# A change to a kernel

A Trainium2 kernel in raw Bass. Each change is traced through the code before it is run; then its result is given, and at the end why.

## The inputs

From the reference program:

~~~python
D_MODEL = 1024
BATCH = 1
SEQ = 2048
DEPTH = 1
CHUNK = 64
Q_BLOCK = 128
EPS = 1e-6
MLA_HEADS = 8
MLA_NOPE = 64
MLA_ROPE = 32
MLA_V = 64
MLA_QK = MLA_NOPE + MLA_ROPE
Q_LORA = 768
KV_LORA = 256
ROPE_THETA = 10000.0
MLA_WIDTH = MLA_HEADS * MLA_V
HG_HEADS = 8
HG_DK = 64
HG_DV = 64
HG_KEY_WIDTH = HG_HEADS * HG_DK
HG_WIDTH = HG_HEADS * HG_DV
HG_BLOCK = 32
N_BRANCH = 2
IN_SPLITS = (Q_LORA, KV_LORA, MLA_ROPE, MLA_WIDTH,
             HG_KEY_WIDTH, HG_KEY_WIDTH, HG_WIDTH, HG_WIDTH,
             N_BRANCH * D_MODEL)
D_IN = sum(IN_SPLITS)
kernel_name = "hybrid_mla_hgrn2_gated_merge"
_drawn_inputs = setup_inputs
def setup_inputs(seed: int = 0) -> dict:
    key = jax.random.key(seed)
    ks = jax.random.split(key, 14)
    def nrm(k, shape, fan_in):
        return jax.random.normal(k, shape, jnp.float32) * (fan_in ** -0.5)
    def gain(k, shape):
        return 1.0 + 0.02 * jax.random.normal(k, shape, jnp.float32)
    return {
        "x": jax.random.normal(ks[0], (BATCH, SEQ, D_MODEL), jnp.float32),
        "g_pre": gain(ks[1], (DEPTH, D_MODEL)),
        "w_in": nrm(ks[2], (DEPTH, D_MODEL, D_IN), D_MODEL),
        "b_gate": 0.01 * jax.random.normal(ks[3], (DEPTH, N_BRANCH * D_MODEL), jnp.float32),
        "g_q": gain(ks[4], (DEPTH, Q_LORA)),
        "w_uq": nrm(ks[5], (DEPTH, Q_LORA, MLA_HEADS * MLA_QK), Q_LORA),
        "g_kv": gain(ks[6], (DEPTH, KV_LORA)),
        "w_ukv": nrm(ks[7], (DEPTH, KV_LORA, MLA_HEADS * (MLA_NOPE + MLA_V)), KV_LORA),
        "lb_logits": 0.1 * jax.random.normal(ks[8], (DEPTH + 1, HG_KEY_WIDTH), jnp.float32),
        "g_hgrn": gain(ks[9], (DEPTH, HG_DV)),
        "w_branch_a": nrm(ks[10], (DEPTH, MLA_WIDTH, D_MODEL), MLA_WIDTH),
        "w_branch_b": nrm(ks[11], (DEPTH, HG_WIDTH, D_MODEL), HG_WIDTH),
        "w_out": nrm(ks[12], (DEPTH, D_MODEL, D_MODEL), D_MODEL),
        "g_post": gain(ks[13], (DEPTH, D_MODEL)),
    }
def setup_inputs(seed=0):
    import zlib
    import numpy as np
    out = dict(_drawn_inputs(seed))
    spreads = {}
    factors = {'b_gate': 8.0, 'g_q': 8.0, 'g_kv': 8.0, 'g_hgrn': 3.768, 'g_post': 3.88}
    for name, (base, spread) in spreads.items():
        noise = np.random.default_rng([zlib.crc32(name.encode()), seed]).standard_normal(out[name].shape)
        drawn = base * np.exp(spread * noise) if base else spread * noise
        out[name] = __import__('jax').numpy.asarray(drawn.astype(out[name].dtype))
    for name, factor in factors.items():
        out[name] = (out[name] * factor).astype(out[name].dtype)
    return out
~~~

## The kernel

This version passes the check below. Parts that the changes do not touch are left out, as marked.

~~~python
import numpy as np
import concourse.bass as bass
from concourse import mybir
from contextlib import ExitStack
F32 = mybir.dt.float32
F32R = mybir.dt.float32r
ALU = mybir.AluOpType
ACT = mybir.ActivationFunctionType
AX = mybir.AxisListType
ds = bass.ds
P = 128
S = 2048
# ... lines 13 to 15 left out
BLK = 512
NB = S // BLK
TPB = BLK // P
EPS = 1e-6
HEADS = 8
NOPE, ROPE, VD = 64, 32, 64
QK = NOPE + ROPE
Q_LORA, KV_LORA = 768, 256
KQ, KKV = Q_LORA // P, KV_LORA // P
# ... lines 25 to 30 left out
PAIRS = HEADS // 2
# ... lines 32 to 42 left out
N_LORA = KQ + KKV
T_HQ = N_LORA
T_HF = T_HQ + KW
T_PE = T_HF + KW
# ... lines 47 to 49 left out
def three_products(pe, out, a, b, first, last):
    (a_hi, a_lo), (b_hi, b_lo) = a, b
    pe.matmul(out, a_hi, b_hi, start=first, stop=False)
    pe.matmul(out, a_hi, b_lo, start=False, stop=False)
    return pe.matmul(out, a_lo, b_hi, start=False, stop=last)
# ... lines 55 to 62 left out
        def sb(name, shape, dt=F32):
            return ctx.enter_context(nc.sbuf_tensor(name, shape, dt))
        def sem(name):
            sems.append(nc.alloc_semaphore(name))
            return sems[-1]
# ... lines 68 to 75 left out
        gain = sb("gain", [P, KD])
# ... lines 77 to 80 left out
        bank = ctx.enter_context(nc.psum_tensor("bankA", [P, 8, BLK], F32))
        const_in = sem("const_in")
# ... lines 83 to 86 left out
        std_ready = sem("std_ready")
# ... lines 88 to 94 left out
        w_ready = sem("w_ready")
# ... lines 96 to 98 left out
        stored = [sem(f"stored{i}") for i in range(4)]
# ... lines 100 to 390 left out
        def sb(name, shape, dt=F32):
            return ctx.enter_context(nc.sbuf_tensor("shared_" + name, shape, dt))
# ... lines 393 to 397 left out
        self.gain = sb("gain", [P, VD])
# ... lines 399 to 411 left out
def merge_logits_and_recurrence(nc, hT_hi, hT_lo, shared, w_in, projT, hgTok, oB):
# ... lines 413 to 418 left out
    with ExitStack() as ctx:
        def sb(name, shape, dt=F32):
            return ctx.enter_context(nc.sbuf_tensor("d_" + name, shape, dt))
        def sem(name):
            sems.append(nc.alloc_semaphore("d_" + name))
            return sems[-1]
# ... lines 425 to 446 left out
        ident, causal, bias, gain, lb, span = shared.ident, shared.causal, shared.bias, shared.gain, shared.lb, shared.span
        inside = sb("inside", [P, BLK], mybir.dt.bfloat16)
        eps = sb("eps", [P, 1])
        bank = ctx.enter_context(nc.psum_tensor("bankD", [P, 8, BLK], F32))
# ... lines 451 to 458 left out
        prod_done = sem("prod_done")
        logits_out = sem("logits_out")
        stored = [sem("stored0"), sem("stored1")]
# ... lines 462 to 465 left out
        k_ready = sem("k_ready")
# ... lines 467 to 512 left out
        with nc.Block() as block:
# ... lines 514 to 562 left out
                def split_weights(n):
                    for half in range(2):
                        ks = slice(half * KD // 2, (half + 1) * KD // 2)
                        pool.wait_ge(w_hi_done, n * 2 + (half + 1))
                        pool.tensor_tensor(w_lo[:, ks], w_raw[:, ks], w_hi[:, ks].bitcast(F32), ALU.subtract)\
                            .then_inc(w_split, 1)
# ... lines 569 to 669 left out
            def _(dve):
                dve.sem_inc(ki_lo, 1)
                def round_weights(n, half):
                    if half == 0:
                        dve.wait_ge(w_arrived, n * 16 + 16)
                        dve.wait_ge(half_used, n + 1)
                    else:
                        dve.wait_ge(prod_done, n * NB + NB)
                    ks = slice(half * KD // 2, (half + 1) * KD // 2)
                    dve.tensor_copy(w_hi[:, ks], w_raw[:, ks]).then_inc(w_hi_done, 1)
# ... lines 680 to 706 left out
                def unit(pair, blk, n, more):
# ... lines 708 to 752 left out
                    dve.tensor_tensor(o_lo[:], o_sum[:], o_sum[:], ALU.mult).then_inc(sq_ready, 1)
# ... lines 754 to 756 left out
                    dve.tensor_tensor(o_sum[:].rearrange("p h t n -> p (h t) n"), o_sum[:].rearrange("p h t n -> p (h t) n"),
                                      rms[:].unsqueeze(2).to_broadcast([P, 2 * TPB, VD]), ALU.mult).then_inc(normed, 1)
                    dve.wait_ge(normed, n + 1)
                    dve.wait_ge(o_stored, n * 16 + 16)
                    dve.tensor_tensor(o_out[:].rearrange("p t h n -> p h t n"), o_sum[:],
                                      gain[:].unsqueeze(1).unsqueeze(1).to_broadcast([P, 2, TPB, VD]), ALU.mult).then_inc(o_ready, 1)
# ... lines 763 to 774 left out
            def _(pe):
# ... lines 776 to 786 left out
                def turn_k(n):
                    pe.wait_ge(kd_ready, n + 1)
                    pe.wait_ge(o_sum_ready, n * 2 + 2)
                    for t in range(TPB):
                        cols = slice(t * P, (t + 1) * P)
                        last = pe.transpose(bank[:, B_TURN[0], cols], e[:, cols], ident[:])
                    last.then_inc(ket_turned, 1)
                def updates(n):
                    pe.wait_ge(ket_lo, n + 1)
                    pe.wait_ge(v_in, n * 16 + 16)
                    for t in range(TPB):
                        for i, (of_k, of_v) in enumerate(((0, slice(0, VD)), (0, slice(VD, 2 * VD)), (1, slice(0, VD)))):
                            for c in range(CPT):
                                rows = HALVES[c]
# ... lines 801 to 804 left out
                def within_blocks(n):
                    pe.wait_ge(a_lo, n * 2 + 2)
                    for t in range(TPB):
                        cols = slice(t * P, (t + 1) * P)
# ... lines 809 to 823 left out
                def turn_outputs(n, hh):
                    pe.wait_ge(o_fm_ready, n * 2 + (hh + 1))
                    for t in range(TPB):
                        cols = slice(t * P, (t + 1) * P)
                        last = pe.transpose(bank[:, B_TURN[hh], cols], o_fm[:, cols], ident[:])
                    last.then_inc(o_turned, 1)
                pe.sem_inc(prod_done, 4)
# ... lines 831 to 834 left out
                with pe.Fori(0, UNITS) as n:
                    for g in range(NB * KD):
# ... lines 837 to 853 left out
                        cols = slice(j * BLK, (j + 1) * BLK)
                        last = three_products(pe, bank[:, j % 2], (w_hi[:, k], w_lo[:, k]),
                                              (hT_hi[:, k, cols], hT_lo[:, k, cols]), k == 0, k == KD - 1)
                        if k == KD - 1:
                            last.then_inc(prod_done, 1)
                        elif j == NB - 1 and k == KD // 2 - 1:
                            last.then_inc(half_used, 1)
# ... lines 861 to 873 stand in the diff
    with ExitStack() as ctx:
        def sb(name, shape, dt=F32):
            return ctx.enter_context(nc.sbuf_tensor("b_" + name, shape, dt))
        def sem(name):
            sems.append(nc.alloc_semaphore("b_" + name))
            return sems[-1]
        c_hi = sb("c_hi", [P, 2, N_LORA, BLK], F32R)
        c_lo = sb("c_lo", [P, 2, N_LORA, BLK], F32R)
        wq_hi = sb("wq_hi", [P, KQ, X_END], F32R)
        wq_lo = sb("wq_lo", [P, KQ, X_END], F32R)
        wk_hi = sb("wk_hi", [P, KKV, W], F32R)
        wk_lo = sb("wk_lo", [P, KKV, W], F32R)
        wv_hi = sb("wv_hi", [P, KKV, W], F32R)
        wv_lo = sb("wv_lo", [P, KKV, W], F32R)
        wq_raw = sb("wq_raw", [P, KQ, HEADS * QK])
        wkv_raw = sb("wkv_raw", [P, KKV, HEADS * P])
        out = sb("out", [P, OUTS, 2, BLK], F32R)
        turned = sb("turned", [P, TURNED, BLK])
        cross = sb("cross", [P, 2, BLK])
        cos_sin = sb("cos_sin", [P, 2, BLK])
        cs_q = sb("cs_q", [P, 2, BLK])
# ... lines 895 to 903 stand in the diff
        eps = sb("eps", [P, 1])
        std = sb("std", [P, 2, TT])
        rstd = sb("rstd", [P, 2, TT])
        bank = ctx.enter_context(nc.psum_tensor("bankB", [P, 8, BLK], F32))
        const_in = sem("const_in")
        const_set = sem("const_set")
        wkv_in = sem("wkv_in")
        wq_in = sem("wq_in")
        w_hi_ready = sem("w_hi_ready")
        w_ready = sem("w_ready")
        c_in = [[sem(f"c_in{u}_{g}") for g in range(2)] for u in range(2)]
        cs_in = sem("cs_in")
        k_in = sem("k_in")
# ... lines 917 to 923 stand in the diff
        spread_done = sem("spread_done")
        rs_ready = sem("rs_ready")
        cs_ready = sem("cs_ready")
        prod_done = sem("prod_done")
        turned_ready = sem("turned_ready")
        cross_ready = sem("cross_ready")
        out_hi = sem("out_hi")
        out_lo = sem("out_lo")
        v_hi = sem("v_hi")
# ... lines 933 to 942 stand in the diff
        wq_v = wq_raw[:].rearrange("p k (h n) -> p k h n", n=QK)
        def per_head(ap, n):
            return ap.rearrange("p (h n) -> p h n", n=n)
        KV_PARTS = [(hi[:, k], lo[:, k], wkv_v[:, k, :, n0:n0 + NOPE], NOPE, KQ + k)
                    for hi, lo, n0 in ((wk_hi, wk_lo, 0), (wv_hi, wv_lo, NOPE)) for k in range(KKV)]
# ... lines 948 to 956 stand in the diff
                def load_c(blk, g):
                    first, end = TILES[g][0], TILES[g][-1] + 1
                    sp.dma_start(c_lo[:, blk % 2, first:end].bitcast(F32),
                                 projT[first:end, :, block_cols(blk)].rearrange("k p n -> p k n")).then_inc(c_in[blk % 2][g], 16)
                def load_cs(blk):
                    for part, row in ((0, NOPE), (1, QK + HALF_ROPE)):
# ... lines 963 to 1067 stand in the diff
                        if n >= 2:
# ... lines 1069 to 1126 stand in the diff
                def split_weights(m):
                    hi, lo, raw, n, k = W_PARTS[m]
# ... lines 1129 to 1175 stand in the diff
                    dve.wait_ge(prod_done, e1 + 1)
                    turn_free(u1)
                    dve.tensor_tensor(y1, x1, cs_q[:, 0], ALU.mult).then_inc(cross_ready, 1)
                    dve.tensor_tensor(cross[:, 1], x1, cs_q[:, 1], ALU.mult).then_inc(cross_ready, 1)
                    dve.wait_ge(prod_done, e2 + 1)
                    dve.tensor_tensor(cross[:, 0], x2, cs_q[:, 1], ALU.mult).then_inc(cross_ready, 1)
                    turn_free(u2)
                    dve.tensor_tensor(y2, x2, cs_q[:, 0], ALU.mult).then_inc(cross_ready, 1)
# ... lines 1184 to 1230 stand in the diff
                    for t in range(TPB):
                        at = blk * TPB + t
                        last = pe.matmul(bank[:, B_SPREAD, t * P:(t + 1) * P], rstd[:, g, at:at + 1].to_broadcast([P, P]), ident[:],
# ... lines 1234 to 1281 stand in the diff
def attention_schedule():
    def tiles(*blocks):
        return [(b, j) for b in blocks for j in range(TPB * (b + 1))]
    def dealt(some, n):
        return [some[i * len(some) // n:(i + 1) * len(some) // n] for i in range(n)]
    steps = [[LED + r, some, None, None] for r, some in enumerate(dealt(tiles(0, 1), TPB) + dealt(tiles(2), TPB))]
    steps += [[r, some, None, None] for r, some in enumerate(dealt(tiles(3), LED))]
# ... lines 1289 to 1295 left out
def attention(nc, qnT, qpT, knT, kpT, vTok, ident_d, oA):
# ... lines 1297 to 1300 left out
    TILE_AT, TILES = {}, 0
# ... lines 1302 to 1308 left out
    for _, tiles, _, o_block in STEPS:
        for tile in tiles:
            TURN_AT[tile], TILE_AT[tile] = TURNS, TILES
# ... lines 1312 to 1328 left out
    def width(i, c):
        return BLK if c < i // TPB else (i % TPB + 1) * P
    sems = []
    with ExitStack() as ctx:
        def sb(name, shape, dt=F32):
            return ctx.enter_context(nc.sbuf_tensor(name, shape, dt))
        def sem(name):
            sems.append(nc.alloc_semaphore("c_" + name))
            return sems[-1]
# ... lines 1338 to 1341 left out
        RING = 6
# ... lines 1343 to 1354 left out
        sums = sb("sums", [P, NB, TPB, 2])
        total = sb("total", [P, TPB])
        inv = sb("inv", [P, TPB])
        scores = ctx.enter_context(nc.psum_tensor("scores", [P, 4, BLK], F32))
        turn = ctx.enter_context(nc.psum_tensor("turn", [P, 3, BLK], F32))
        o_acc = ctx.enter_context(nc.psum_tensor("o_acc", [P, BLK], F32))
        const_in = sem("const_in")
# ... lines 1362 to 1384 left out
        with nc.Block() as block:
            @block.sync
            def _(sp):
                sp.dma_start(ident[:], ident_d).then_inc(const_in, 16)
                for u in range(2):
                    for part in range(2):
                        sp.dma_start(k_sb[PE_ROWS, u, part].bitcast(F32), kpT[part]).then_inc(kp_in, 16)
# ... lines 1392 to 1618 left out
def merge_and_output(nc, x, oA, oB, gateTok, projT, w_branch_a, w_branch_b, w_out, g_post, ident_d, result):
    sems = []
    with ExitStack() as ctx:
        def sb(name, shape, dt=F32):
            return ctx.enter_context(nc.sbuf_tensor("e_" + name, shape, dt))
        def sem(name):
            sems.append(nc.alloc_semaphore("e_" + name))
            return sems[-1]
# ... lines 1627 to 1632 left out
        with nc.sbuf_tensor("e_first_in", [P, 2 * TPB, 2, BLK], F32) as first_in:
# ... lines 1634 to 1644 left out
        gain = sb("gain", [P, D])
# ... lines 1646 to 1650 left out
        bank = ctx.enter_context(nc.psum_tensor("bankE", [P, 8, BLK], F32))
        B_TURN = 4
        const_in = sem("const_in")
# ... lines 1654 to 1678 left out
        std_ready = sem("std_ready")
# ... lines 1680 to 1682 left out
        stored = [sem("stored0"), sem("stored1")]
        PAIRS_PB = KD + TPB
        Q = 2 * TPB
# ... lines 1686 to 1749 left out
                def split_weights(n, u):
                    pool.wait_ge(wb_rounded, n + 1)
                    pool.tensor_tensor(wb_lo[:, u], wb_raw[:, u], wb_hi[:, u].bitcast(F32), ALU.subtract).then_inc(wb_ready, 1)
# ... lines 1753 to 1778 left out
                def round_weights(blk, m):
                    blk, m = blk + m // KD, m % KD
                    act.wait_ge(wb_in[m % 2], blk * (16 * KD) + (m // 2 + 1) * 32)
                    act.wait_ge(pair_done, blk * PAIRS_PB + (m + 5 if m >= 2 else m + 5 - TPB))
                    act.activation(wb_hi[:, m % 2], wb_raw[:, m % 2], ACT.Copy).then_inc(wb_rounded, 1)
# ... lines 1784 to 1938 left out
    projT = scratch("projT", N_FM, P, S)
    gateTok = scratch("gateTok", 2, TT, P, W)
    hgTok = scratch("hgTok", TT, P, 2 * W)
    qnT = scratch("qnT", PAIRS, 2, P, S)
    qpT = scratch("qpT", 2, 2, P, S)
    knT = scratch("knT", PAIRS, 2, P, S)
    kpT = scratch("kpT", 2, ROPE, S)
    vTok = scratch("vTok", HEADS, P, TT, P)
# ... lines 1947 to 1985 left out
~~~

## The check

Each version is built for the chip and then run in the instruction-level simulator with its race detector on. The run must end, and the outputs must be finite and agree with the reference within bounds. A version can fail by a data race, a semaphore race, a deadlock, NaN or inf, wrong values, a read of memory that it has not written, or a refusal by the build. The simulator fills memory that was never written with NaN and refuses most reads of bytes that still belong to an earlier tile.

## Change 1, to the kernel above

~~~diff
--- before.py
+++ after.py
@@ -861,13 +861,16 @@
     clear_semaphores(nc, sems)
 PE_ROWS, ROT_ROWS = slice(NOPE, QK), slice(QK, P)
 def latent_projections(nc, projT, g_q, g_kv, w_uq, w_ukv, rope_d, ident_d, qnT, qpT, knT, kpT, vTok):
-    K_AT, V_AT, N_AT, X_AT, EV = 0, PAIRS, PAIRS + TPB, 2 * PAIRS + TPB, 2 * PAIRS + TPB + 2
-    TU = EV - TPB
+    V_AT, KV_EV = PAIRS, PAIRS + TPB
+    X_AT, Q_EV = PAIRS, PAIRS + 2
+    Q_FIRST, E_END = NB * KV_EV, NB * (KV_EV + Q_EV)
     RING, OUTS, TURNED = 6, 4, 3
     B_SPREAD, B_SUMS = 6, 7
     HALF_ROPE = ROPE // 2
     X1, X2, X_END = W, W + P, W + 2 * P
     KV, Q = 0, 1
+    NORMS = ((KV, 0), (KV, 1), (KV, 2), (Q, 0), (KV, 3), (Q, 1), (Q, 2), (Q, 3))
+    NORM_AT = {norm: n for n, norm in enumerate(NORMS)}
     TILES = (tuple(range(KQ, N_LORA)), tuple(range(KQ)))
     N_WKV, N_WQ = 2 * KKV, 3 * KQ
     sems = []
@@ -895,9 +898,10 @@
         rs = sb("rs", [P, 2, BLK])
         sq = sb("sq", [P, 2, BLK])
         acc = sb("acc", [P, 2, BLK])
-        k_x = sb("k_x", [HALF_ROPE, 2, BLK])
-        k_t = sb("k_t", [HALF_ROPE, 2, BLK])
-        k_out = sb("k_out", [HALF_ROPE, 2, 2, BLK], F32R)
+        k_x = sb("k_x", [NB * HALF_ROPE, 2, BLK])
+        k_cs = sb("k_cs", [NB * HALF_ROPE, 2, BLK])
+        k_t = sb("k_t", [NB * HALF_ROPE, 2, BLK])
+        k_out = sb("k_out", [NB * HALF_ROPE, 2, BLK], F32R)
         ident = sb("ident", [P, P])
         ones = sb("ones", [P, 1])
         gain = sb("gain", [P, N_LORA])
@@ -917,7 +921,7 @@
         sq_ready = sem("sq_ready")
         sq_added = sem("sq_added")
         c_hi_ready = sem("c_hi_ready")
-        c_ready = sem("c_ready")
+        c_ready = [sem("ckv_ready"), sem("cq_ready")]
         sums_done = sem("sums_done")
         std_ready = sem("std_ready")
         rstd_ready = sem("rstd_ready")
@@ -933,10 +937,14 @@
         v_lo = sem("v_lo")
         stored = [sem(f"stored{i}") for i in range(OUTS)]
         k_step = sem("k_step")
-        k_ready = sem("k_ready")
+        k_turned = sem("k_turned")
+        k_hi = sem("k_hi")
+        k_lo = sem("k_lo")
         k_stored = sem("k_stored")
-        def turn_use(blk, i):
-            return blk * TU + (i if i < V_AT else i - TPB)
+        def number(g, blk, i):
+            return blk * KV_EV + i if g == KV else Q_FIRST + blk * Q_EV + i
+        def turn_use(g, blk, i):
+            return blk * PAIRS + i if g == KV else NB * PAIRS + blk * Q_EV + i
         def block_cols(blk):
             return slice(blk * BLK, (blk + 1) * BLK)
         wkv_v = wkv_raw[:].rearrange("p k (h n) -> p k h n", n=P)
@@ -948,9 +956,36 @@
         Q_PARTS = [(wq_hi[:, k, to:to + HEADS * n], wq_lo[:, k, to:to + HEADS * n], wq_v[:, k, :, of:of + n], n, k)
                    for k in range(KQ) for to, of, n in ((0, 0, NOPE), (X1, NOPE, HALF_ROPE), (X2, NOPE + HALF_ROPE, HALF_ROPE))]
         W_PARTS = KV_PARTS + Q_PARTS
-        def prepared_at(blk):
-            return {2 + m: [m] for m in range(N_LORA)} if blk else {6 + m: [m] for m in range(N_LORA)}
-        ORDER = [(KV, t) for t in TILES[KV]] + [(Q, t) for t in TILES[Q]]
+        PREPARED = [(KV, 0, 0), (KV, 0, 1)]
+        BESIDE = {}
+        def beside(g, blk, i, *jobs):
+            BESIDE[g, blk, i] = jobs
+            PREPARED.extend(job[1:] for job in jobs if job[0] == "c")
+        beside(KV, 0, 2, ("c", KV, 1, 0))
+        beside(KV, 0, 3, ("c", KV, 1, 1))
+        for i in range(4):
+            beside(KV, 0, 4 + i, ("w", 2 * i), ("w", 2 * i + 1))
+        for i in range(2):
+            beside(KV, 1, i, ("w", 8 + 2 * i), ("w", 9 + 2 * i))
+        beside(KV, 1, 2, ("c", KV, 2, 0))
+        beside(KV, 1, 3, ("c", KV, 2, 1))
+        for i in range(4):
+            beside(KV, 1, 4 + i, ("c", Q, 0, i))
+        for i in range(2):
+            beside(KV, 2, i, ("c", Q, 0, 4 + i))
+        beside(KV, 2, 2, ("c", KV, 3, 0))
+        beside(KV, 2, 3, ("c", KV, 3, 1))
+        for i in range(3):
+            beside(KV, 2, 4 + i, ("w", 12 + 2 * i), ("w", 13 + 2 * i))
+        for i in range(KQ):
+            beside(KV, 3, 1 + i, ("c", Q, 1, i))
+        for blk in (1, 2):
+            beside(Q, blk, 0, ("c", Q, blk + 1, 0), ("c", Q, blk + 1, 1))
+            for i in range(4):
+                beside(Q, blk, 1 + i, ("c", Q, blk + 1, 2 + i))
+        PREPARED_AT = {c: n for n, c in enumerate(PREPARED)}
+        BLOCKS = [(KV, blk) for blk in range(NB)] + [(Q, blk) for blk in range(NB)]
+        EVICTIONS = (KV_EV, Q_EV)
         with nc.Block() as block:
             @block.sync
             def _(sp):
@@ -963,105 +998,96 @@
                         for h in range(HEADS):
                             sp.dma_start(cos_sin[h * HALF_ROPE:(h + 1) * HALF_ROPE, part],
                                          rope_d[row:row + HALF_ROPE, block_cols(blk)]).then_inc(cs_in, 16)
-                def load_k(blk):
+                def load_k():
+                    for blk in range(NB):
+                        to, cols = slice(blk * HALF_ROPE, (blk + 1) * HALF_ROPE), block_cols(blk)
+                        for part, row in ((0, NOPE), (1, QK + HALF_ROPE)):
+                            rows = slice(NOPE + part * HALF_ROPE, NOPE + (part + 1) * HALF_ROPE)
+                            sp.dma_start(k_x[to, part], projT[T_PE, rows, cols]).then_inc(k_in, 16)
+                            sp.dma_start(k_cs[to, part], rope_d[row:row + HALF_ROPE, cols]).then_inc(k_in, 16)
+                def store_k(y):
+                    sp.wait_ge(k_lo, y + 1)
+                    for blk in range(NB):
+                        for part in range(2):
+                            sp.dma_start(kpT[part, y * HALF_ROPE:(y + 1) * HALF_ROPE, block_cols(blk)],
+                                         k_out[blk * HALF_ROPE:(blk + 1) * HALF_ROPE, part].bitcast(F32)).then_inc(k_stored, 16)
+                def store(g, blk, i):
+                    e, cols = number(g, blk, i), block_cols(blk)
+                    if g == KV and i >= V_AT:
+                        sp.wait_ge(v_lo, blk * TPB + i - V_AT + 1)
+                    else:
+                        sp.wait_ge(out_lo, turn_use(g, blk, i) + 1)
                     for part in range(2):
-                        rows = slice(NOPE + part * HALF_ROPE, NOPE + (part + 1) * HALF_ROPE)
-                        sp.dma_start(k_x[:, part], projT[T_PE, rows, block_cols(blk)]).then_inc(k_in, 16)
+                        src = out[:, e % OUTS, part].bitcast(F32)
+                        if g == KV and i < V_AT:
+                            dma = sp.dma_start(knT[i, part, :, cols], src)
+                        elif g == KV:
+                            dma = sp.dma_start(vTok[part * 4:(part + 1) * 4, :, blk * TPB + i - V_AT, :].rearrange("h p n -> p h n"),
+                                               src.rearrange("p (h n) -> p h n", n=2 * VD))
+                        elif i < X_AT:
+                            dma = sp.dma_start(qnT[i, part, :, cols], src)
+                        else:
+                            dma = sp.dma_start(qpT[part, i - X_AT, :, cols], src)
+                        dma.then_inc(stored[e % OUTS], 16)
+                sp.dma_start(gain[:, KQ:], g_kv.rearrange("o (k p) -> p (o k)", p=P),
+                             allow_slow_non_contiguous=True).then_inc(const_in, 16)
                 sp.dma_start(wkv_raw[:], w_ukv.rearrange("(k p) n -> p k n", p=P)).then_inc(wkv_in, 16)
                 load_c(0, KV)
                 sp.dma_start(gain[:, 0:KQ], g_q.rearrange("o (k p) -> p (o k)", p=P),
                              allow_slow_non_contiguous=True).then_inc(const_in, 16)
-                sp.dma_start(gain[:, KQ:], g_kv.rearrange("o (k p) -> p (o k)", p=P),
-                             allow_slow_non_contiguous=True).then_inc(const_in, 16)
                 sp.dma_start(ident[:], ident_d).then_inc(const_in, 16)
+                load_c(1, KV)
+                sp.dma_start(wq_raw[:], w_uq.rearrange("(k p) n -> p k n", p=P)).then_inc(wq_in, 16)
                 load_c(0, Q)
-                sp.dma_start(wq_raw[:], w_uq.rearrange("(k p) n -> p k n", p=P)).then_inc(wq_in, 16)
-                for g in range(2):
-                    load_c(1, g)
-                load_cs(0)
-                load_k(0)
-                for blk in range(NB):
-                    cols = block_cols(blk)
-                    for i in range(EV):
-                        e = blk * EV + i
-                        if i == X_AT and blk + 2 < NB:
-                            sp.wait_ge(prod_done, (blk + 1) * EV)
-                            for g in range(2):
-                                load_c(blk + 2, g)
-                        if V_AT <= i < N_AT:
-                            sp.wait_ge(v_lo, blk * TPB + (i - V_AT + 1))
-                        else:
-                            sp.wait_ge(out_lo, turn_use(blk, i) + 1)
-                        for part in range(2):
-                            src = out[:, e % OUTS, part].bitcast(F32)
-                            if i < V_AT:
-                                dma = sp.dma_start(knT[i - K_AT, part, :, cols], src)
-                            elif i < N_AT:
-                                dma = sp.dma_start(vTok[part * 4:(part + 1) * 4, :, blk * TPB + i - V_AT, :].rearrange("h p n -> p h n"),
-                                                   src.rearrange("p (h n) -> p h n", n=2 * VD))
-                            elif i < X_AT:
-                                dma = sp.dma_start(qnT[i - N_AT, part, :, cols], src)
-                            else:
-                                dma = sp.dma_start(qpT[part, i - X_AT, :, cols], src)
-                            dma.then_inc(stored[e % OUTS], 16)
-                        if i == N_AT:
-                            sp.wait_ge(k_ready, blk * 4 + 4)
-                            for y in range(2):
-                                for part in range(2):
-                                    sp.dma_start(kpT[part, y * HALF_ROPE:(y + 1) * HALF_ROPE, cols], k_out[:, y, part].bitcast(F32))\
-                                      .then_inc(k_stored, 16)
-                            if blk + 1 < NB:
-                                load_k(blk + 1)
-                                sp.wait_ge(cs_ready, blk * 2 + 2)
-                                load_cs(blk + 1)
+                load_c(1, Q)
+                for g, blk in BLOCKS:
+                    for i in range(EVICTIONS[g]):
+                        if g == KV and i == KV_EV - 2 and blk + 2 < NB:
+                            sp.wait_ge(prod_done, number(KV, blk + 1, 0))
+                            load_c(blk + 2, KV)
+                        if g == Q and i == X_AT and blk + 2 < NB:
+                            sp.wait_ge(prod_done, number(Q, blk + 1, 0))
+                            load_c(blk + 2, Q)
+                        store(g, blk, i)
+                        if (g, blk, i) == (Q, 0, 2):
+                            store_k(0)
+                    if g == KV and blk == 0:
+                        load_cs(0)
+                    if g == KV and blk == 1:
+                        load_k()
+                    if g == Q:
+                        if blk == 0:
+                            store_k(1)
+                        if blk + 1 < NB:
+                            sp.wait_ge(cs_ready, blk * 2 + 2)
+                            load_cs(blk + 1)
                 for slot, s in enumerate(stored):
-                    sp.wait_ge(s, 32 * (NB * EV // OUTS))
-                sp.wait_ge(k_stored, 64 * NB)
+                    sp.wait_ge(s, 32 * (E_END // OUTS))
+                sp.wait_ge(k_stored, 16 * 4 * NB)
             @block.gpsimd
             def _(pool):
                 pool.memset(eps[:], EPS).then_inc(const_set, 1)
                 pool.memset(ones[:], 1.0).then_inc(const_set, 1)
-                def split_out(blk, i):
-                    e, use = blk * EV + i, turn_use(blk, i)
+                def split_out(g, blk, i):
+                    e, use = number(g, blk, i), turn_use(g, blk, i)
                     pool.wait_ge(out_hi, use + 1)
                     pool.tensor_tensor(out[:, e % OUTS, 1], turned[:, use % TURNED], out[:, e % OUTS, 0].bitcast(F32), ALU.subtract)\
                         .then_inc(out_lo, 1)
-                def shared_key(blk):
-                    pool.wait_ge(k_in, 32 * (blk + 1))
-                    pool.wait_ge(cs_in, 16 * 2 * HEADS * (blk + 1))
-                    if blk > 0:
-                        pool.wait_ge(k_stored, 64 * blk)
-                    for y, of, op in ((0, 0, ALU.subtract), (1, 1, ALU.add)):
-                        n = blk * 8 + y * 4
-                        if n > 0:
-                            pool.wait_ge(k_ready, blk * 4 + y * 2)
-                        pool.tensor_tensor(k_t[:, 0], k_x[:, of], cos_sin[0:HALF_ROPE, 0], ALU.mult).then_inc(k_step, 1)
-                        pool.tensor_tensor(k_t[:, 1], k_x[:, 1 - of], cos_sin[0:HALF_ROPE, 1], ALU.mult).then_inc(k_step, 1)
-                        pool.wait_ge(k_step, n + 2)
-                        pool.tensor_tensor(k_t[:, 0], k_t[:, 0], k_t[:, 1], op).then_inc(k_step, 1)
-                        pool.wait_ge(k_step, n + 3)
-                        pool.tensor_scalar(k_out[:, y, 0], k_t[:, 0], 1.0, None, ALU.mult).then_inc(k_step, 1)
-                        pool.wait_ge(k_step, n + 4)
-                        pool.tensor_tensor(k_out[:, y, 1], k_t[:, 0], k_out[:, y, 0].bitcast(F32), ALU.subtract).then_inc(k_ready, 2)
-                for blk in range(NB):
-                    for i in range(EV):
-                        if i == V_AT:
-                            shared_key(blk)
-                        if not V_AT <= i < N_AT:
-                            split_out(blk, i)
+                for g, blk in BLOCKS:
+                    for i in range(V_AT if g == KV else Q_EV):
+                        split_out(g, blk, i)
             @block.scalar
             def _(act):
                 act.wait_ge(const_set, 2)
                 def round_weights(m):
                     hi, lo, raw, n, k = W_PARTS[m]
                     act.activation(per_head(hi, n), raw, ACT.Copy, scale=gain[:, k:k + 1]).then_inc(w_hi_ready, 1)
-                def prepare(blk, m):
-                    g, tile = ORDER[m]
-                    n, u = blk * N_LORA + m, blk % 2
+                def prepare(g, blk, m):
+                    tile, n, u = TILES[g][m], PREPARED_AT[g, blk, m], blk % 2
                     act.wait_ge(c_in[u][g], blk // 2 * 16 + 16)
-                    if tile == TILES[g][0]:
+                    if m == 0:
                         if blk > 0:
-                            act.wait_ge(sums_done, blk * 2 + g - 1)
+                            act.wait_ge(sums_done, NORM_AT[g, blk - 1] + 1)
                         dst = acc[:, g]
                     else:
                         dst = sq[:, n % 2]
@@ -1069,58 +1095,73 @@
                             act.wait_ge(sq_added, n - 1)
                     act.activation(dst, c_lo[:, u, tile].bitcast(F32), ACT.Square).then_inc(sq_ready, 1)
                     if blk >= 2:
-                        act.wait_ge(prod_done, (blk - 1) * EV)
+                        act.wait_ge(prod_done, number(g, blk - 1, 0))
                     act.activation(c_hi[:, u, tile], c_lo[:, u, tile].bitcast(F32), ACT.Copy).then_inc(c_hi_ready, 1)
-                def root(blk, g, width):
-                    n = blk * 2 + g
+                def root(g, blk):
+                    n = NORM_AT[g, blk]
                     act.wait_ge(sums_done, n + 1)
                     cols = slice(blk * TPB, (blk + 1) * TPB)
                     act.activation(std[:, g, cols], bank[:, B_SUMS, n * TPB:(n + 1) * TPB], ACT.Sqrt, bias=eps[:, 0:1],
-                                   scale=1.0 / width).then_inc(std_ready, 1)
-                def take_spread(blk, g):
-                    n = blk * 2 + g
+                                   scale=1.0 / (KV_LORA, Q_LORA)[g]).then_inc(std_ready, 1)
+                def take_spread(g, blk):
+                    n = NORM_AT[g, blk]
                     act.wait_ge(spread_done, n + 1)
-                    if blk > 0:
-                        act.wait_ge(turned_ready, turn_use(blk - 1, (V_AT if g == KV else X_AT) - 1) + 1)
+                    if g == KV and blk > 0:
+                        act.wait_ge(turned_ready, turn_use(KV, blk - 1, V_AT - 1) + 1)
+                    if g == Q and blk > 0:
+                        act.wait_ge(cs_ready, blk * 2)
                     act.activation(rs[:, g], bank[:, B_SPREAD], ACT.Copy).then_inc(rs_ready, 1)
-                def evict(blk, i):
-                    e = blk * EV + i
+                def evict(g, blk, i):
+                    e = number(g, blk, i)
                     if e >= OUTS:
                         act.wait_ge(stored[e % OUTS], e // OUTS * 32)
-                    if V_AT <= i < N_AT:
+                    if g == KV and i >= V_AT:
                         t = blk * TPB + i - V_AT
                         act.wait_ge(prod_done, e + 1)
                         act.activation(out[:, e % OUTS].rearrange("p a (h c n) -> p (a h) c n", c=2, n=VD)[:, :, 0],
                                        per_head(bank[:, e % RING], VD), ACT.Copy, scale=rstd[:, KV, t:t + 1]).then_inc(v_hi, 1)
                     else:
-                        use = turn_use(blk, i)
+                        use = turn_use(g, blk, i)
                         act.wait_ge(turned_ready, use + 1)
                         act.activation(out[:, e % OUTS, 0], turned[:, use % TURNED], ACT.Copy).then_inc(out_hi, 1)
+                def round_shared_key(y):
+                    act.wait_ge(k_turned, y + 1)
+                    if y == 1:
+                        act.wait_ge(k_stored, 16 * 2 * NB)
+                    act.activation(k_out[:, 0], k_t[:, 0], ACT.Copy).then_inc(k_hi, 1)
                 act.wait_ge(const_in, 48)
                 act.wait_ge(wkv_in, 16)
                 for m in range(KKV):
                     round_weights(m)
                 for m in range(KKV):
-                    prepare(0, m)
+                    prepare(KV, 0, m)
                 for m in range(KKV, N_WKV):
                     round_weights(m)
-                for blk in range(NB):
-                    root(blk, KV, KV_LORA)
-                    take_spread(blk, KV)
-                    for i in range(EV):
-                        evict(blk, i)
-                        if blk == 0 and i < KQ:
-                            prepare(0, KKV + i)
-                            if i == 0:
-                                act.wait_ge(wq_in, 16)
-                            for m in range(N_WKV + 3 * i, N_WKV + 3 * i + 3):
-                                round_weights(m)
-                        if blk + 1 < NB:
-                            for m in prepared_at(blk).get(i, []):
-                                prepare(blk + 1, m)
-                        if i == N_AT - 1:
-                            root(blk, Q, Q_LORA)
-                            take_spread(blk, Q)
+                root(KV, 0)
+                for g, blk in BLOCKS:
+                    if g == KV or blk > 0:
+                        take_spread(g, blk)
+                    for i in range(EVICTIONS[g]):
+                        evict(g, blk, i)
+                        for job in BESIDE.get((g, blk, i), ()):
+                            if job[0] == "c":
+                                prepare(*job[1:])
+                            else:
+                                if job[1] == 0:
+                                    act.wait_ge(wq_in, 16)
+                                round_weights(N_WKV + job[1])
+                        if (g, blk, i) == (KV, 2, 5):
+                            root(Q, 0)
+                        if (g, blk, i) == (KV, 2, 7):
+                            take_spread(Q, 0)
+                        if g == Q and blk == 0 and i in (1, 3):
+                            round_shared_key(i // 2)
+                    if g == KV and blk + 1 < NB:
+                        root(KV, blk + 1)
+                    if (g, blk) == (KV, NB - 1):
+                        root(Q, 1)
+                    if g == Q and 0 < blk < NB - 1:
+                        root(Q, blk + 1)
             @block.vector
             def _(dve):
                 dve.wait_ge(const_in, 48)
@@ -1129,47 +1170,45 @@
                     dve.wait_ge(w_hi_ready, m + 1)
                     dve.scalar_tensor_tensor(per_head(lo, n), raw, gain[:, k:k + 1], per_head(hi, n).bitcast(F32),
                                              ALU.mult, ALU.subtract).then_inc(w_ready, 1)
-                def prepare(blk, m):
-                    g, tile = ORDER[m]
-                    n, u = blk * N_LORA + m, blk % 2
+                def prepare(g, blk, m):
+                    tile, n, u = TILES[g][m], PREPARED_AT[g, blk, m], blk % 2
                     dve.wait_ge(sq_ready, n + 1)
                     if n > 0:
                         dve.wait_ge(sq_added, n)
-                    if tile == TILES[g][0]:
+                    if m == 0:
                         dve.sem_inc(sq_added, 1)
                     else:
                         dve.tensor_tensor(acc[:, g], acc[:, g], sq[:, n % 2], ALU.add).then_inc(sq_added, 1)
                     dve.wait_ge(c_hi_ready, n + 1)
                     dve.tensor_tensor(c_lo[:, u, tile], c_lo[:, u, tile].bitcast(F32), c_hi[:, u, tile].bitcast(F32), ALU.subtract)\
-                       .then_inc(c_ready, 1)
-                def inverse(blk, g):
+                       .then_inc(c_ready[g], 1)
+                def inverse(g, blk):
                     cols = slice(blk * TPB, (blk + 1) * TPB)
-                    dve.wait_ge(std_ready, blk * 2 + g + 1)
+                    dve.wait_ge(std_ready, NORM_AT[g, blk] + 1)
                     dve.reciprocal(rstd[:, g, cols], std[:, g, cols]).then_inc(rstd_ready, 1)
                 def scaled_table(blk):
                     dve.wait_ge(cs_in, 16 * 2 * HEADS * (blk + 1))
-                    dve.wait_ge(rs_ready, blk * 2 + 2)
+                    dve.wait_ge(rs_ready, NORM_AT[Q, blk] + 1)
                     for part in range(2):
                         dve.tensor_tensor(cs_q[:, part], cos_sin[:, part], rs[:, Q], ALU.mult).then_inc(cs_ready, 1)
                 def turn_free(use):
                     if use >= TURNED:
                         dve.wait_ge(out_lo, use - TURNED + 1)
-                def scale(blk, i):
-                    e, use = blk * EV + i, turn_use(blk, i)
-                    g = KV if i < V_AT else Q
+                def scale(g, blk, i):
+                    e, use = number(g, blk, i), turn_use(g, blk, i)
                     dve.wait_ge(prod_done, e + 1)
-                    dve.wait_ge(rs_ready, blk * 2 + g + 1)
+                    dve.wait_ge(rs_ready, NORM_AT[g, blk] + 1)
                     turn_free(use)
                     dve.tensor_tensor(turned[:, use % TURNED], bank[:, e % RING], rs[:, g], ALU.mult).then_inc(turned_ready, 1)
                 def split_value(blk, i):
-                    e, t = blk * EV + i, blk * TPB + i - V_AT
+                    e, t = number(KV, blk, i), blk * TPB + i - V_AT
                     dve.wait_ge(v_hi, t + 1)
                     o = out[:, e % OUTS].rearrange("p a (h c n) -> p (a h) c n", c=2, n=VD)
                     dve.scalar_tensor_tensor(o[:, :, 1], per_head(bank[:, e % RING], VD), rstd[:, KV, t:t + 1],
                                              o[:, :, 0].bitcast(F32), ALU.mult, ALU.subtract).then_inc(v_lo, 1)
                 def rotate(blk):
-                    e1, e2 = blk * EV + X_AT, blk * EV + X_AT + 1
-                    u1, u2 = turn_use(blk, X_AT), turn_use(blk, X_AT + 1)
+                    e1, e2 = number(Q, blk, X_AT), number(Q, blk, X_AT + 1)
+                    u1, u2 = turn_use(Q, blk, X_AT), turn_use(Q, blk, X_AT + 1)
                     x1, x2 = bank[:, e1 % RING], bank[:, e2 % RING]
                     y1, y2 = turned[:, u1 % TURNED], turned[:, u2 % TURNED]
                     dve.wait_ge(cs_ready, blk * 2 + 2)
@@ -1184,47 +1223,66 @@
                     dve.wait_ge(cross_ready, blk * 4 + 4)
                     dve.tensor_tensor(y1, y1, cross[:, 0], ALU.subtract).then_inc(turned_ready, 1)
                     dve.tensor_tensor(y2, y2, cross[:, 1], ALU.add).then_inc(turned_ready, 1)
+                def turn_shared_key(y):
+                    if y == 0:
+                        dve.wait_ge(k_in, 16 * 4 * NB)
+                    else:
+                        dve.wait_ge(k_lo, y)
+                    dve.tensor_tensor(k_t[:, 0], k_x[:, y], k_cs[:, 0], ALU.mult).then_inc(k_step, 1)
+                    dve.tensor_tensor(k_t[:, 1], k_x[:, 1 - y], k_cs[:, 1], ALU.mult).then_inc(k_step, 1)
+                    dve.wait_ge(k_step, y * 2 + 2)
+                    dve.tensor_tensor(k_t[:, 0], k_t[:, 0], k_t[:, 1], (ALU.subtract, ALU.add)[y]).then_inc(k_turned, 1)
+                def split_shared_key(y):
+                    dve.wait_ge(k_hi, y + 1)
+                    dve.tensor_tensor(k_out[:, 1], k_t[:, 0], k_out[:, 0].bitcast(F32), ALU.subtract).then_inc(k_lo, 1)
                 for m in range(KKV):
                     split_weights(m)
                 for m in range(KKV):
-                    prepare(0, m)
+                    prepare(KV, 0, m)
                 for m in range(KKV, N_WKV):
                     split_weights(m)
-                for blk in range(NB):
-                    inverse(blk, KV)
-                    for i in range(X_AT):
-                        if V_AT <= i < N_AT:
+                inverse(KV, 0)
+                for g, blk in BLOCKS:
+                    for i in range(EVICTIONS[g]):
+                        if g == KV and i >= V_AT:
                             split_value(blk, i)
-                        else:
-                            scale(blk, i)
-                        if blk == 0 and i < KQ:
-                            prepare(0, KKV + i)
-                            for m in range(N_WKV + 3 * i, N_WKV + 3 * i + 3):
-                                split_weights(m)
-                        if blk + 1 < NB:
-                            for m in prepared_at(blk).get(i, []):
-                                prepare(blk + 1, m)
-                        if i == N_AT - 1:
-                            inverse(blk, Q)
+                        elif i < X_AT:
+                            scale(g, blk, i)
+                        elif i == X_AT:
                             scaled_table(blk)
-                    rotate(blk)
-                    for i in (X_AT, X_AT + 1):
-                        if blk + 1 < NB:
-                            for m in prepared_at(blk).get(i, []):
-                                prepare(blk + 1, m)
+                            rotate(blk)
+                        for job in BESIDE.get((g, blk, i), ()):
+                            if job[0] == "c":
+                                prepare(*job[1:])
+                            else:
+                                split_weights(N_WKV + job[1])
+                        if (g, blk, i) == (KV, 2, 5):
+                            inverse(Q, 0)
+                        if g == Q and blk == 0 and 0 < i < X_AT:
+                            (turn_shared_key, split_shared_key)[(i - 1) % 2]((i - 1) // 2)
+                    if (g, blk) == (Q, 0):
+                        split_shared_key(1)
+                    if g == KV and blk + 1 < NB:
+                        inverse(KV, blk + 1)
+                    if (g, blk) == (KV, NB - 1):
+                        inverse(Q, 1)
+                    if g == Q and 0 < blk < NB - 1:
+                        inverse(Q, blk + 1)
             @block.tensor
             def _(pe):
                 pe.wait_ge(const_in, 48)
                 pe.wait_ge(const_set, 2)
-                def sums(blk, g):
-                    n = blk * 2 + g
-                    pe.wait_ge(sq_added, blk * N_LORA + (KKV if g == KV else N_LORA))
+                def sums(g, blk):
+                    n = NORM_AT[g, blk]
+                    pe.wait_ge(sq_added, PREPARED_AT[g, blk, len(TILES[g]) - 1] + 1)
+                    if n > 0:
+                        pe.wait_ge(std_ready, n)
                     for t in range(TPB):
                         last = pe.matmul(bank[:, B_SUMS, n * TPB + t:n * TPB + t + 1], acc[:, g, t * P:(t + 1) * P], ones[:],
                                          start=True, stop=True)
                     last.then_inc(sums_done, 1)
-                def spread(blk, g):
-                    n = blk * 2 + g
+                def spread(g, blk):
+                    n = NORM_AT[g, blk]
                     pe.wait_ge(rstd_ready, n + 1)
                     if n > 0:
                         pe.wait_ge(rs_ready, n)
@@ -1234,48 +1292,45 @@
                                          start=True, stop=True)
                     last.then_inc(spread_done, 1)
                 def bank_read(e):
-                    blk, i = e // EV, e % EV
-                    if V_AT <= i < N_AT:
+                    g = KV if e < Q_FIRST else Q
+                    blk, i = (e - number(g, 0, 0)) // EVICTIONS[g], (e - number(g, 0, 0)) % EVICTIONS[g]
+                    if g == KV and i >= V_AT:
                         pe.wait_ge(v_lo, blk * TPB + i - V_AT + 1)
                     elif i < X_AT:
-                        pe.wait_ge(turned_ready, turn_use(blk, i) + 1)
+                        pe.wait_ge(turned_ready, turn_use(g, blk, i) + 1)
                     else:
                         pe.wait_ge(cross_ready, blk * 4 + 2 * (i - X_AT + 1))
-                for blk in range(NB):
+                SUMS_AFTER = {(KV, 0, 1): (KV, 0), (KV, 0, 6): (KV, 1), (KV, 1, 6): (KV, 2), (KV, 2, 4): (Q, 0), (KV, 2, 6): (KV, 3),
+                              (KV, 3, 7): (Q, 1), (Q, 1, 5): (Q, 2), (Q, 2, 5): (Q, 3)}
+                SPREAD_AFTER = {(KV, 0, 3): (KV, 0), (KV, 1, 1): (KV, 1), (KV, 2, 1): (KV, 2), (KV, 2, 7): (Q, 0), (KV, 3, 1): (KV, 3),
+                                (Q, 1, 0): (Q, 1), (Q, 2, 0): (Q, 2), (Q, 3, 0): (Q, 3)}
+                for g, blk in BLOCKS:
                     u = blk % 2
-                    for i in range(EV):
-                        e = blk * EV + i
-                        if i == K_AT:
-                            pe.wait_ge(w_ready, KKV)
-                            pe.wait_ge(c_ready, blk * N_LORA + KKV)
-                        if i == V_AT and blk == 0:
+                    for i in range(EVICTIONS[g]):
+                        e = number(g, blk, i)
+                        if i == 0:
+                            pe.wait_ge(c_ready[g], (blk + 1) * len(TILES[g]))
+                            if blk == 0:
+                                pe.wait_ge(w_ready, KKV if g == KV else N_WKV + N_WQ)
+                        if (g, blk, i) == (KV, 0, V_AT):
                             pe.wait_ge(w_ready, N_WKV)
-                        if i == N_AT:
-                            pe.wait_ge(w_ready, N_WKV + N_WQ)
-                            pe.wait_ge(c_ready, blk * N_LORA + N_LORA)
                         if e >= RING:
                             bank_read(e - RING)
-                        dst = bank[:, e % RING]
-                        for k in range(KQ if i >= N_AT else KKV):
-                            if i < V_AT:
-                                of = slice(i * P, (i + 1) * P)
-                                a, b = (wk_hi[:, k, of], wk_lo[:, k, of]), (c_hi[:, u, KQ + k], c_lo[:, u, KQ + k])
-                            elif i < N_AT:
-                                rows = slice((i - V_AT) * P, (i - V_AT + 1) * P)
-                                a, b = (c_hi[:, u, KQ + k, rows], c_lo[:, u, KQ + k, rows]), (wv_hi[:, k], wv_lo[:, k])
+                        dst, depth = bank[:, e % RING], len(TILES[g])
+                        for k, tile in enumerate(TILES[g]):
+                            of = slice(i % V_AT * P, (i % V_AT + 1) * P) if g == KV else slice(i * P, (i + 1) * P)
+                            if g == KV and i < V_AT:
+                                a, b = (wk_hi[:, k, of], wk_lo[:, k, of]), (c_hi[:, u, tile], c_lo[:, u, tile])
+                            elif g == KV:
+                                a, b = (c_hi[:, u, tile, of], c_lo[:, u, tile, of]), (wv_hi[:, k], wv_lo[:, k])
                             else:
-                                of = slice((i - N_AT) * P, (i - N_AT + 1) * P)
-                                a, b = (wq_hi[:, k, of], wq_lo[:, k, of]), (c_hi[:, u, k], c_lo[:, u, k])
-                            last = three_products(pe, dst, a, b, k == 0, k == (KQ if i >= N_AT else KKV) - 1)
+                                a, b = (wq_hi[:, k, of], wq_lo[:, k, of]), (c_hi[:, u, tile], c_lo[:, u, tile])
+                            last = three_products(pe, dst, a, b, k == 0, k == depth - 1)
                         last.then_inc(prod_done, 1)
-                        if i == K_AT + 1:
-                            sums(blk, KV)
-                        if i == V_AT - 1:
-                            spread(blk, KV)
-                        if i == (V_AT if blk else N_AT) - 1:
-                            sums(blk, Q)
-                        if i == N_AT:
-                            spread(blk, Q)
+                        if (g, blk, i) in SUMS_AFTER:
+                            sums(*SUMS_AFTER[g, blk, i])
+                        if (g, blk, i) in SPREAD_AFTER:
+                            spread(*SPREAD_AFTER[g, blk, i])
     clear_semaphores(nc, sems)
 AHEAD = 2
 LED = 2 * TPB
~~~

### Trace

1. Diff, in order.
 - Constants: V_AT=4, KV_EV=8, X_AT=4, Q_EV=6, Q_FIRST=32, E_END=56; `NORMS` orders eight norms.
 - Buffers: k_x, k_t, k_out grow to 64 partitions, k_cs is new, k_out loses one dimension.
 - Semaphores: c_ready becomes two; k_turned, k_hi, k_lo replace k_ready.
 - Index helpers: `number`, `turn_use`, the BESIDE and PREPARED tables.
 - SP: loads, stores, load_k, store_k. Pool: shared_key is gone, split_out remains.
 - ACT: prepare, root, take_spread, evict, round_shared_key.
 - DVE: the same jobs, plus turn_shared_key and split_shared_key.
 - PE: sums with a new std_ready wait, spread, bank_read, product loop.

2. Numbering. KV products are e=0..31 and Q products e=32..55. Turned uses are 0..15 for KV and 16..39 for Q. The stores number 56, so each of four slots gets 14 stores of 32, and the final wait is 32*14. `bank_read(e-6)` at e=32 gives e=26, KV block 3, i=2, turned_ready 15. At e=38 it gives (Q,0,0), turned_ready 17. At e=42 it gives (Q,0,4), cross_ready 2, which covers both reads of x1. At e=43 it asks for 4. The counts agree.

3. Space. Free bytes per partition: k_x 4096 and k_t 4096 are unchanged, k_out drops from 8192 to 4096, k_cs adds 4096. Net growth is zero.

4. Preparation numbers. The order is KV0 n=0,1; KV1 2,3; KV2 4,5; Q0 6..11; KV3 12,13; Q1 14..19; Q2 20..25; Q3 26..31. The BESIDE keys run in that same order on ACT and DVE. Weight jobs are 8 + 4 + 6 = 18 = N_WQ, in rising order, so w_ready reaches 22. wq_in is waited for at job 0. The Q slice reaches column 768 = X_END.

5. Could ACT overwrite acc before PE has summed it? `act.wait_ge(sums_done, NORM_AT[g, blk - 1] + 1)` asks 1, 2, 3 for KV1..3 and 4, 6, 7 for Q1..3. PE sums norms in order 0..7, so each count identifies the right norm. sq slot n%2 is guarded by sq_added n-1, which covers use n-2. Closed.

6. Does the new `pe.wait_ge(std_ready, n)` deadlock? Norm 1 is summed after (KV,0,6) and needs root(KV,0), issued before the ACT loop. Norm 3 is summed after (KV,2,4), needs sq_added 12 from jobs at (KV,2,1), and root(KV,2) at the end of KV1. Norm 4 after (KV,2,6) needs root(Q,0), placed after evict(KV,2,5), whose product already exists. Norm 5 after (KV,3,7) needs sq_added 20, done beside (KV,3,6). Norm 6 after (Q,1,5) needs sq_added 26, beside (Q,1,4), so evict(Q,1,4) and rotate(1). Those need product (Q,1,5), already issued, and spread(Q,1), issued after (Q,1,0). Norm 7 repeats this with root(Q,2). No cycle. The wait also separates PE writes from ACT reads in B_SUMS, which the Trainium skill on PSUM says collide by bank and quadrant.

7. Spreads. PE issues them in norm order: (KV,0,3), (KV,1,1), (KV,2,1), (KV,2,7), (KV,3,1), (Q,1,0), (Q,2,0), (Q,3,0). Each waits rs_ready n. Norm 3 needs inverse(Q,0), at DVE (KV,2,5), and ACT takes it after evict(KV,2,7). Norm 4 waits rs_ready 4 from that take, while its rstd comes from inverse(KV,3) after DVE's KV2 block. Both precede what waits on them. Overwriting rs[:, Q] waits cs_ready 2*blk, after scaled_table(blk-1); the earlier scales were already evicted by ACT through turned_ready. rs[:, KV] waits turned_ready 4*blk. Closed.

8. c buffers. load_c(2,KV) waits prod_done 8, and (Q,2) waits prod_done 38, the ends of the products using u=0. SP waits at (Q,0,4), before storing i=4. Product e=37 needs only bank_read(31), v_lo 16, so no store after that point is needed. load_c(3,Q) waits prod_done 44; e=43 needs cross_ready 4 from rotate(0), whose turn_free needs out_lo 19, from already reachable Pool work. c_hi rewriting in ACT waits the same numbers. c_in has one transfer in flight per semaphore: the next is issued only after products that consumed the previous one.

9. Batched shared key. load_k issues 16 transfers, so k_in 256 equals 16*4*4. k_x[:, y] with k_cs keeps the old formulas: y=0 subtracts, y=1 adds, and k_step waits are 2 and 4. k_cs is filled from the same rope rows as cos_sin, for each block's 16 partitions, before the first read. All DVE operands begin at partition 0, so the two-quadrant hang in the Trainium skill does not arise.

10. Could k_out be rewritten under its store? store_k(0) waits k_lo 1 and issues 8 transfers, 128. round_shared_key(1) waits 16*2*4=128 before writing k_out[:, 0]; split_shared_key(1) waits k_hi 2, which follows it. store_k(1) waits k_lo 2, so its increments cannot meet the wait for 128. Final k_stored is 256. k_t is rewritten at y=1 only after k_lo 1, itself after k_hi 1, so ACT has read it.

11. Does this stall? ACT round(1), after evict(Q,0,3), needs SP past store (Q,0,2) and split_shared_key(0), at DVE i=2, which needs ACT round(0) after evict(Q,0,1). All are earlier in each queue. DVE then performs rotate(0) without needing round(1), and splits key 1 after the block. SP's store_k(1) comes after store(Q,0,5), which needs evict(Q,0,5); ACT reaches that after round(1). The chain ends.

12. cos_sin. load_cs(0) is issued after KV0; later loads wait cs_ready 2*blk+2, both table reads. Pool no longer reads cos_sin, so nothing is lost by the dropped k_ready wait. cs_in 256 per block is a full count, with no second batch in flight.

13. Constants. Three transfers still feed const_in, and all waits are for 48, so reordering them is harmless.

14. out and turned. evict waits stored e//4*32; Pool follows out_hi; DVE turned slots wait out_lo use-2. At use 20, out_lo 18 covers use 17. Value tiles follow v_hi, then v_lo, and bank_read waits v_lo. Closed.

15. Weighing: no fault was found. The riskiest new access is the second rounding into k_out[:, 0] while the first store may still read it, closed by `act.wait_ge(k_stored, 16 * 2 * NB)`. The next riskiest is the interleaved norm order, closed by the counts in steps 5 to 7. The forecast is a pass.

Verdict before the run: it passes the check (chance of passing: 88 in 100).

### Result

The version passed the check. It also gave the right result on a Trainium2 chip.

## Why change 1 passed

A near version failed with a data race:

~~~text
PsumBankConflict: PSUM bank conflict (core 0): PE WRITE(bankB) and the earlier Activation READ(bankB) both use PSUM bank 7, partitions 0-31, and nothing orders them: the earlier instruction is Activation instruction #774 and engine PE is only synchronized with Activation instructions through #766.
Prior Instruction I-4599 : ACT Activation wait:S[b_sums_done]>=4 out=[dt.float32@b_std_set+16:[[32, 128], [1, 4]]] in=[dt.float32@bankB_set+3596:[[4096, 128], [1, 4]], dt.float32@b_eps_set:[[1, 128], [1, 1]], 0.0013020833333333333, 0] func=ActivationFunctionType.Sqrt  update:S[b_std_ready]++1
[cut]
~~~

From that version to this one:

~~~diff
--- before.py
+++ after.py
@@ -1050,4 +1050,6 @@
                             load_c(blk + 2, Q)
                         store(g, blk, i)
+                        if (g, blk, i) == (Q, 0, 2):
+                            store_k(0)
                     if g == KV and blk == 0:
                         load_cs(0)
@@ -1056,5 +1058,4 @@
                     if g == Q:
                         if blk == 0:
-                            store_k(0)
                             store_k(1)
                         if blk + 1 < NB:
@@ -1154,6 +1155,6 @@
                         if (g, blk, i) == (KV, 2, 7):
                             take_spread(Q, 0)
-                        if g == Q and blk == 0 and i < 2:
-                            round_shared_key(i)
+                        if g == Q and blk == 0 and i in (1, 3):
+                            round_shared_key(i // 2)
                     if g == KV and blk + 1 < NB:
                         root(KV, blk + 1)
@@ -1226,4 +1227,6 @@
                     if y == 0:
                         dve.wait_ge(k_in, 16 * 4 * NB)
+                    else:
+                        dve.wait_ge(k_lo, y)
                     dve.tensor_tensor(k_t[:, 0], k_x[:, y], k_cs[:, 0], ALU.mult).then_inc(k_step, 1)
                     dve.tensor_tensor(k_t[:, 1], k_x[:, 1 - y], k_cs[:, 1], ALU.mult).then_inc(k_step, 1)
@@ -1273,4 +1276,6 @@
                     n = NORM_AT[g, blk]
                     pe.wait_ge(sq_added, PREPARED_AT[g, blk, len(TILES[g]) - 1] + 1)
+                    if n > 0:
+                        pe.wait_ge(std_ready, n)
                     for t in range(TPB):
                         last = pe.matmul(bank[:, B_SUMS, n * TPB + t:n * TPB + t + 1], acc[:, g, t * P:(t + 1) * P], ones[:],
~~~

The fragile place is bank 7, `B_SUMS`, which PE fills for one norm while ACT reads another. `SUMS_AFTER` gives `(KV, 2, 4): (Q, 0)` and `(KV, 2, 6): (KV, 3)`, while the spread of (Q, 0) comes only after (KV, 2, 7). A spread waits `rstd_ready`, which follows the root, and for the other norms it stands between the root and the next sums. Norm 4 is summed before norm 3 is spread, so that chain is missing there.

`pe.wait_ge(std_ready, n)` restores it: at n=4 it needs four completed roots, the fourth being `root(Q, 0)`.

The message shows that wait absent. The ACT read waits `b_sums_done` for 4, has scale 0.0013020833333333333 = 1/768 and offset 3596 = 7*512 + 3*4, so it is `root(Q, 0)`. The PE write is not named; it is likely `sums(KV, 3)`, on other columns. The Trainium skill's PSUM page decides: two engines conflict by bank and quadrant, disjoint columns included. The message reports the same rule.

The wait closes no cycle. ACT reaches `root(Q, 0)` after `evict(KV, 2, 5)`, whose product PE issued before (KV, 2, 6).

The trace in hindsight. The forecast was right. Step 6 decided it: it follows the added wait for norm 4 to `root(Q,0)`, finds no cycle, and states that the wait separates PE writes from ACT reads in bank 7. It does not say that norm 4 is the only one whose sums precede the previous norm's spread, and step 15 ranks the `k_out` rewrite as riskier instead. The passing run settles for this version the doubts about stalls in steps 6, 8 and 11 and about the batched key in steps 9 and 10. The chip's right result agrees, though one result does not prove an ordering. No step rests on a guess.

To carry over. When sums of different norms share one PSUM bank and are interleaved with spreads, list for each PE write the last read of that bank by another engine, at any column, and find the wait that orders them; a chain through a later step such as the spread vanishes when that step moves behind the write.
